# Transformer layer: gated MLA and windowed attention branches, then gated FFN

A Trainium2 kernel in raw Bass, and a series of changes to it. Each change is traced through the code, then its result is given.

The kernel computes one layer for 640 tokens, 512 prompt and 128 sample, with all engines in explicit streams ordered by semaphores whose counts run on across loops. Weights pass in numbered slots: SP loads a slot into one of four `raw` buffers, the Scalar engine copies it to `whi`, the Vector engine subtracts to get `wlo`, and the PE forms each product from three matmuls; `w_raw`, `w_hi`, `w_lo` and `w_used` count these steps. For the sixteen gate slots, `wide` writes alternating pairs of PSUM banks, a Sigmoid reads them into one half of `gate_s`, and SP stores that half to `gates_dram`. The Pool engine builds constants, splits `w_uq`, applies the rotary embedding and copies the sample tails behind the cached keys. Attention blocks, the gated branch products, the output projection and the SiLU feed-forward part follow.

## The inputs

The reference program's inputs, by name, type and shape:

~~~text
x_prompt: float32 [1, 512, 1024]
x_sample: float32 [8, 16, 1024]
cache_mla_ckv: float32 [1, 8, 128, 256]
cache_mla_kpe: float32 [1, 8, 128, 32]
cache_swa_k: float32 [1, 8, 128, 2, 64]
cache_swa_v: float32 [1, 8, 128, 2, 64]
g_pre_mix: float32 [1, 1024]
w_in: float32 [1, 1024, 3488]
g_q: float32 [1, 384]
w_uq: float32 [1, 384, 768]
g_kv: float32 [1, 256]
w_ukv: float32 [1, 256, 8, 128]
swa_sinks: float32 [1, 8]
w_branch: float32 [1, 2, 512, 1024]
w_out: float32 [1, 1024, 1024]
g_post_mix: float32 [1, 1024]
g_pre_ffn: float32 [1, 1024]
w_gate_up: float32 [1, 1024, 5632]
w_down: float32 [1, 2816, 1024]
g_post_ffn: float32 [1, 1024]
~~~

## The kernel

This version passes the check below. Parts that the changes do not touch are left out, as marked.

~~~python
from contextlib import ExitStack
import numpy as np
import concourse.bass as bass
from concourse import mybir
F32 = mybir.dt.float32
F32R = mybir.dt.float32r
BF16 = mybir.dt.bfloat16
ALU = mybir.AluOpType
ACT = mybir.ActivationFunctionType
AX_X = mybir.AxisListType.X
P = 128
D = 1024
SEQ = 512
STREAMS = 8
FRAMES = 16
PAST = 128
CHUNK = 64
TOK = SEQ + STREAMS * FRAMES
TILES = TOK // P
HALF = TOK // 2
KD = D // P
HEADS = 8
NOPE, ROPE, VDIM = 64, 32, 64
QK = NOPE + ROPE
QL, KVL = 384, 256
HD = 64
KV_HEADS = 2
MIX_COLS = 1440
IN_CHUNK = 480
DFF = 2816
KF = DFF // P
EPS = 1e-6
MLA_SCALE = QK ** -0.5
SWA_SCALE = HD ** -0.5
KEYS = PAST + FRAMES
C_KV, C_PE, C_QS, C_KS, C_VS = QL, QL + KVL, QL + KVL + ROPE, 1184, 1312
IN0, G0, G1, BR0, WO0, GU0, DN0 = 0, 12, 20, 28, 36, 44, 88
SLOTS = DN0 + KF
JOBS = (
# ... lines 40 to 46 left out
def job_engine(kind, n):
    if kind == "qlat":
        return "both"
    if kind == "ckv":
        return "dve"
    if kind == "qs":
        return "act"
    return "act" if n % 2 else "dve"
def job_counts():
    act = dve = 0
    out = []
    for kind, n in JOBS:
        who = job_engine(kind, n)
        act += who != "dve"
        dve += who != "act"
        out.append((act, dve))
    return out
JOB_COUNTS = job_counts()
BLOCKS = (
# ... lines 66 to 70 left out
def groups():
    ids, g = [], -1
    last = None
    for kind, a, _, _ in BLOCKS:
        key = (kind, 0 if kind == "swa_s" else a)
        if key != last:
            g += 1
            last = key
        ids.append(g)
    return ids
GROUP = groups()
NB = len(BLOCKS)
FIRST_OF = [n == 0 or GROUP[n - 1] != GROUP[n] for n in range(NB)]
LAST_OF = [n == NB - 1 or GROUP[n + 1] != GROUP[n] for n in range(NB)]
GROUP_KIND = {GROUP[n]: BLOCKS[n][0] for n in range(NB)}
NGROUPS = GROUP[-1] + 1
def lo_groups(upto):
    return sum(GROUP_KIND[g] != "mla_s" for g in range(upto))
def window(c):
    base = max(0, (c // 2 - 1)) * P
    return base, max(0, c - 2) * CHUNK - base, (c + 1) * CHUNK - base
def n_keys(block):
    kind, a, b, _ = block
    if kind == "swa_p":
        return window(a)[2]
    if kind == "mla_p":
        return (b + 1) * P
    return KEYS
def rope_tables():
    half = HD // 2
    inv = np.float32(10000.0) ** (-np.arange(half, dtype=np.float32) / np.float32(half))
    pos = np.concatenate([np.arange(SEQ), PAST + np.arange(STREAMS * FRAMES) % FRAMES]).astype(np.float32)
    ang = (pos[:, None] * inv[None, :].astype(np.float32)).astype(np.float32)
    shape = lambda a: np.ascontiguousarray(
        a.astype(np.float32).reshape(TILES, P, half).transpose(1, 0, 2).reshape(P, TILES * half))
    return shape(np.cos(ang)), shape(np.sin(ang))
def build_layer(nc, x_prompt, x_sample, cache_mla_ckv, cache_mla_kpe, cache_swa_k, cache_swa_v,
# ... lines 108 to 113 left out
    gates_dram = nc.dram_tensor("gates_scratch", (16, P, TOK), F32, kind="Internal").ap()
    x1_dram = nc.dram_tensor("x1_scratch", (P, TILES, D), F32, kind="Internal").ap()
# ... lines 116 to 120 left out
    def x_rows(t):
        return x_prompt[0, t * P:(t + 1) * P, :] if t < 4 else x_sample.rearrange("b t d -> (b t) d")
    def y_rows(t):
        return y_prompt[0, t * P:(t + 1) * P, :] if t < 4 else y_sample.rearrange("b t d -> (b t) d")
    SB0 = 16512
    def at(name, shape, word, dt=F32):
        return nc.alloc_sbuf_tensor_at(name, shape, dt, offset=SB0 + 4 * word)
# ... lines 128 to 155 left out
    def area(name, shape, word, dt=F32):
        return at(name, shape, 9600 + word, dt)
# ... lines 158 to 230 left out
    with ExitStack() as ctx:
        ps = ctx.enter_context(nc.psum_tensor("ps", [P, 8, 512], F32))
        def sem(name):
            return ctx.enter_context(nc.semaphore(name))
        x_in = [sem(f"x_in{t}") for t in range(TILES)]
        gpre_in, tab_in, wuq_in, wukv_in, sink_in = (sem(n) for n in ("gpre_in", "tab_in", "wuq_in", "wukv_in", "sink_in"))
        w_raw = [sem(f"w_raw{r}") for r in range(4)]
        w_hi, w_lo, w_used = sem("w_hi"), sem("w_lo"), sem("w_used")
        const_rdy, sink_rdy = sem("const_rdy"), sem("sink_rdy")
        h_ssq, h_sd, h_rs, h_norm, h_tr, h_hi_rdy = (sem(n) for n in ("h_ssq", "h_sd", "h_rs", "h_norm", "h_tr", "h_hi_rdy"))
# ... lines 241 to 243 left out
        pool_step, z_rdy, z_st, v_s_rdy = sem("pool_step"), sem("z_rdy"), sem("z_st"), sem("v_s_rdy")
        wuq_rdy, q_rdy, tails_rdy = sem("wuq_rdy"), sem("q_rdy"), sem("tails_rdy")
        g_sig = sem("g_sig")
        g_st = [sem("g_st0"), sem("g_st1")]
        job_full, job_act, job_dve = sem("job_full"), sem("job_act"), sem("job_dve")
        kpe_rdy = sem("kpe_rdy")
# ... lines 250 to 254 left out
        g_ld = [sem("g_ld0"), sem("g_ld1")]
        b_prod, b_sum, b_hi, b_lo = sem("b_prod"), sem("b_sum"), sem("b_hi"), sem("b_lo")
        wo_in, wo_mm = sem("wo_in"), sem("wo_mm")
        m_ssq, m_tot, m_sd, m_rs, m_sc, x1_rdy, x1_st = (
# ... lines 259 to 261 left out
        gpo_in, x1_in = sem("gpo_in"), sem("x1_in")
        u_silu, u_prod, u_hi, u_lo = sem("u_silu"), sem("u_prod"), sem("u_hi"), sem("u_lo")
        f_mm, f_ssq, f_tot, f_sd, f_rs, f_sc, y_rdy, y_st = (
            sem(n) for n in ("f_mm", "f_ssq", "f_tot", "f_sd", "f_rs", "f_sc", "y_rdy", "y_st"))
        block = ctx.enter_context(nc.Block())
        def job_emptied(eng, j):
            who = job_engine(*JOBS[j])
            act, dve = JOB_COUNTS[j]
            if who == "act":
                eng.wait_ge(job_act, act)
            else:
                eng.wait_ge(job_dve, dve)
        def job_index(kind, n):
            return JOBS.index((kind, n))
        def rope_out(eng, base, x1v, x2v, cosv, sinv, ta, tb, tc, td, outs):
            eng.tensor_tensor(ta, x1v, cosv, ALU.mult).then_inc(pool_step, 1)
            eng.tensor_tensor(tb, x2v, sinv, ALU.mult).then_inc(pool_step, 1)
            eng.tensor_tensor(tc, x2v, cosv, ALU.mult).then_inc(pool_step, 1)
            eng.tensor_tensor(td, x1v, sinv, ALU.mult).then_inc(pool_step, 1)
            eng.wait_ge(pool_step, base + 4)
            for part, x1o, x2o in outs:
                eng.tensor_tensor(x1o, part(ta), part(tb), ALU.subtract).then_inc(pool_step, 1)
                eng.tensor_tensor(x2o, part(tc), part(td), ALU.add).then_inc(pool_step, 1)
            eng.wait_ge(pool_step, base + 4 + 2 * len(outs))
            return base + 4 + 2 * len(outs)
        def job_copies(kind, n, bank):
            if kind == "ckv":
# ... lines 289 to 332 left out
        def _(sp):
            def load(r, src, width):
                dst = raw[:, r, 0:8 * 128] if width == 128 else raw[:, r, 0:2 * width]
                sp.dma_start(dst.rearrange("p (k n) -> p k n", n=width), src).then_inc(w_raw[r], 16)
# ... lines 337 to 347 left out
            with sp.Fori(0, 3) as it:
                for j in range(4):
                    sp.wait_ge(w_lo, it * 4 + (G0 + j + 1))
                    load(j, win_v[:, :, bass.ds(it * 512 + (MIX_COLS + (4 + j) * P), P)], P)
                    sp.wait_ge(g_sig, it * 4 + (j + 1))
                    sp.dma_start(gates_dram[bass.ds(it * 4 + j, 1)].rearrange("a p n -> (a p) n"),
                                 gate_s[:, j % 2, :]).then_inc(g_st[j % 2], 16)
            sp.wait_ge(job_full, JOBS1)
            sp.dma_start(c_ckv[:], cache_mla_ckv[0].rearrange("b s c -> s b c")).then_inc(cache_in, 16)
# ... lines 357 to 359 left out
            for j in range(4):
                sp.wait_ge(w_lo, G1 + 4 + j + 1)
                load(j, wbr_v[:, :, j * P:(j + 1) * P], P)
                sp.wait_ge(g_sig, 12 + j + 1)
                sp.dma_start(gates_dram[12 + j], gate_s[:, j % 2, :]).then_inc(g_st[j % 2], 16)
            sp.wait_ge(z_st, 16 * 24)
            sp.wait_ge(w_used, BR0)
            sp.dma_start(ckv_new[:], s_ckv[0].rearrange("b t c -> t b c")).then_inc(new_in, 16)
            sp.dma_start(v_new[:], s_v[0, :, PAST - FRAMES:PAST].rearrange("b t g d -> t b (g d)")).then_inc(new_in, 16)
            sp.wait_ge(pv_done, NB)
            sp.wait_ge(g_st[0], 16 * 8)
            sp.wait_ge(g_st[1], 16 * 8)
            gates_v = gates_dram.rearrange("(b m) p n -> m p b n", b=2)
            for m in range(2):
                sp.dma_start(gate_r[:, m], gates_v[m]).then_inc(g_ld[m], 16)
            for m in range(8):
# ... lines 376 to 380 left out
                if m < 6:
                    sp.wait_ge(b_prod, 2 * (m + 1))
                    sp.dma_start(gate_r[:, m % 2], gates_v[m + 2]).then_inc(g_ld[m % 2], 16)
            sp.wait_ge(w_used, WO0)
            sp.wait_ge(b_lo, 8)
            for t in range(TILES):
# ... lines 387 to 406 left out
            for u in range(KF - 4):
                if u == 1:
                    sp.wait_ge(w_used, DN0)
                    sp.wait_ge(x1_st, 16 * TILES)
                    sp.dma_start(x1_r[:], x1_dram).then_inc(x1_in, 16)
# ... lines 412 to 416 left out
                sp.dma_start(y_rows(t), f_t[:, t, :]).then_inc(y_st, 16)
            sp.wait_ge(y_st, 16 * TILES)
        @block.gpsimd
        def _(pool):
            pool.memset(ident[:], 0.0).then_inc(pool_step, 1)
            pool.memset(mask_q[:], 0.0).then_inc(pool_step, 1)
            pool.memset(mask_k[:], 0.0).then_inc(pool_step, 1)
            pool.memset(raw[:, :, 960:1024], 0.0).then_inc(pool_step, 1)
            pool.memset(eps_c[:], EPS).then_inc(pool_step, 1)
            pool.wait_ge(pool_step, 5)
            pool.memset(mask_q[:, 0:CHUNK], 1.0).then_inc(const_rdy, 1)
            pool.memset(mask_k[:, CHUNK:P], -1e30).then_inc(const_rdy, 1)
            pool.affine_select(out=ident[:], in_=ident[:], compare_op=ALU.not_equal, fill=1.0, base=0,
                               pattern=[[-1, P]], channel_multiplier=1).then_inc(const_rdy, 1)
            pool.wait_ge(wuq_in, 16)
            pool.tensor_copy(wuq_hi[:], wuq_raw[:]).then_inc(pool_step, 1)
            pool.wait_ge(pool_step, 6)
            pool.tensor_tensor(wuq_lo[:], wuq_raw[:], wuq_hi[:].bitcast(F32), ALU.subtract).then_inc(wuq_rdy, 1)
            pool.wait_ge(wuq_rdy, 1)
            pool.wait_ge(sink_in, 16 * 9)
            for u in range(2):
                pool.tensor_copy(sink_c[64 * u:64 * u + 64, 0:4], sink_b[64 * u:64 * u + 64, u:8:2]).then_inc(pool_step, 1)
            pool.wait_ge(pool_step, 8)
            pool.tensor_scalar(nsink_c[:, 0:5], sink_c[:, 0:5], -1.0, None, ALU.mult).then_inc(sink_rdy, 1)
            pool.wait_ge(bank_empty, 25)
            pool.wait_ge(tab_in, 16 * 4)
            pool.tensor_copy(v_s[:], z[:, :, C_VS:MIX_COLS]).then_inc(v_s_rdy, 1)
            qk = z[:, :, C_QS:C_VS].rearrange("p t (h d) -> p t h d", d=HD)
            pairs = z[:, :, C_QS:C_KS].rearrange("p t (i g d) -> p t i g d", i=4, g=2)
            qk_outs = [(lambda v, g=g: v[:, :, 4 * g:4 * g + 4, :], pairs[:, :, :, g, 0:32], pairs[:, :, :, g, 32:64])
                       for g in range(2)]
            qk_outs.append((lambda v: v[:, :, 8:10, :], qk[:, :, 8:10, 0:32], qk[:, :, 8:10, 32:64]))
            cos_b = cos_t[:].unsqueeze(2).to_broadcast([P, TILES, 10, 32])
            sin_b = sin_t[:].unsqueeze(2).to_broadcast([P, TILES, 10, 32])
            n = rope_out(pool, 8, qk[:, :, :, 0:32], qk[:, :, :, 32:64], cos_b, sin_b,
                         rope_a[:], rope_b[:], rope_c[:], rope_d[:], qk_outs)
            pe_v = z[:, :, C_PE:C_QS]
# ... lines 454 to 467 left out
            def out(dst, src):
                pool.dma_start(dst, src).then_inc(z_st, 16)
# ... lines 470 to 475 left out
            for b in range(STREAMS):
                rows = slice(b * FRAMES, (b + 1) * FRAMES)
                out(s_k[0, b, PAST - FRAMES:PAST].rearrange("s g d -> s (g d)"), z[rows, 4, C_KS:C_VS])
                out(s_v[0, b, PAST - FRAMES:PAST].rearrange("s g d -> s (g d)"), z[rows, 4, C_VS:MIX_COLS])
            out(s_k[0, :, 0:PAST - FRAMES], cache_swa_k[0, :, FRAMES:PAST])
            out(s_v[0, :, 0:PAST - FRAMES], cache_swa_v[0, :, FRAMES:PAST])
            job_emptied(pool, JOBS1 - 1)
            job_emptied(pool, JOBS1 - 2)
            cos_q = cos_t[:, :, 0:32:2].unsqueeze(2).to_broadcast([P, TILES, HEADS, 16])
            sin_q = sin_t[:, :, 0:32:2].unsqueeze(2).to_broadcast([P, TILES, HEADS, 16])
            n = rope_out(pool, n, q_t[:, :, :, NOPE:NOPE + 16], q_t[:, :, :, NOPE + 16:QK], cos_q, sin_q,
                         qro_a[:], qro_b[:], qro_c[:], qro_d[:],
                         [(lambda v: v, q_t[:, :, :, NOPE:NOPE + 16], q_t[:, :, :, NOPE + 16:QK])])
            pool.tensor_copy(eps_c[:, 1:2], eps_c[:, 0:1]).then_inc(q_rdy, 1)
            for ct in range(2):
                pool.tensor_copy(ckv_Ta[:, ct, :, PAST:KEYS],
                                 ckv_T[:, ct, SEQ:TOK].rearrange("p (b t) -> p b t", t=FRAMES)).then_inc(tails_rdy, 1)
            pool.tensor_copy(k_Ta[:, :, PAST:KEYS], ks_T[:, SEQ:TOK].rearrange("p (b t) -> p b t", t=FRAMES)).then_inc(tails_rdy, 1)
            pool.wait_ge(tails_rdy, 3)
            pool.tensor_copy(kpe_Ta[64:96, :, PAST:KEYS],
                             kpe_T[64:96, SEQ:TOK].rearrange("p (b t) -> p b t", t=FRAMES)).then_inc(tails_rdy, 1)
            pool.wait_ge(z_st, 16 * 24)
        @block.scalar
        def _(act):
            act.dma_start(gpre_b[:], g_pre_mix.to_broadcast([P, D])).then_inc(gpre_in, 16)
            act.dma_start(wuq_raw[:], w_uq[0].rearrange("(k p) n -> p k n", p=P)).then_inc(wuq_in, 16)
            act.dma_start(cos_t[:], cos_dram.rearrange("p (t c) -> p t c", t=TILES)).then_inc(tab_in, 16)
            act.dma_start(sin_t[:], sin_dram.rearrange("p (t c) -> p t c", t=TILES)).then_inc(tab_in, 16)
            act.dma_start(gq_b[:], g_q.to_broadcast([P, QL])).then_inc(tab_in, 16)
            act.dma_start(gkv_b[:], g_kv.to_broadcast([P, KVL])).then_inc(tab_in, 16)
            for k in range(2):
                act.dma_start(w_uk[:, k], w_ukv[0, k * P:(k + 1) * P, :, 0:NOPE]).then_inc(wukv_in, 16)
                act.dma_start(w_uv[:, k], w_ukv[0, k * P:(k + 1) * P, :, NOPE:NOPE + VDIM]).then_inc(wukv_in, 16)
            act.dma_start(sink_b[:], swa_sinks.to_broadcast([P, HEADS])).then_inc(sink_in, 16)
            for h in range(HEADS):
                act.dma_start(sink_c[h * FRAMES:(h + 1) * FRAMES, 4:5],
                              swa_sinks[:, h:h + 1].to_broadcast([FRAMES, 1])).then_inc(sink_in, 16)
            def split_hi(s, r, arrived):
                act.wait_ge(w_raw[r], arrived)
                act.activation(whi[:, r % 2, :], raw[:, r, :], ACT.Copy).then_inc(w_hi, 1)
            def after_slot(base, it, j):
                s = it * 4 + (base + j)
                act.wait_ge(w_used, s + 1)
                r = (base + j + 2) % 4
                split_hi(s, r, it * 16 + 16 * ((base + j + 2) // 4 + 1))
            act.wait_ge(const_rdy, 3)
            for t in range(TILES):
# ... lines 523 to 535 left out
                               ps[:, 5 + n % 3, :].rearrange("p (k n) -> p k n", k=4), ACT.Copy).then_inc(h_hi_rdy, 1)
            with act.Fori(0, 3) as it:
                for j in range(4):
                    after_slot(IN0, it, j)
            act.wait_ge(bank_empty, 25)
            for i, (lo, width) in enumerate(((0, QL), (QL, KVL))):
                for t in range(TILES):
                    if i or t:
                        act.wait_ge(z_ssq, i * TILES + t)
                    act.activation(junk_h[:, 0:width], z[:, t, lo:lo + width], ACT.Square,
                                   accum_out=ssq_z[:, i, t:t + 1]).then_inc(z_ssq, 1)
            for i, width in enumerate((QL, KVL)):
                act.wait_ge(z_ssq, 2 * TILES)
                act.activation(sd_z[:, i, 0:TILES], ssq_z[:, i, 0:TILES], ACT.Sqrt, scale=1.0 / width,
                               bias=eps_c[:, 0:1]).then_inc(z_sd, 1)
            def gates(base):
                with act.Fori(0, 2) as it:
                    for j in range(4):
                        b = 2 * (j % 2)
                        act.wait_ge(w_used, it * 4 + (base + j + 1))
                        if j >= 2:
                            act.wait_ge(g_st[j % 2], it * 32 + (base - G0) * 8 + 16)
                        act.activation(gate_s[:, j % 2, :].rearrange("p (n c) -> p n c", n=2), ps[:, b:b + 2, 0:HALF],
                                       ACT.Sigmoid).then_inc(g_sig, 1)
                        after_slot(base, it, j)
                    for u in range(2):
                        act.wait_ge(g_st[u], it * 32 + (base - G0) * 8 + 32)
            def job(j):
                kind, n = JOBS[j]
                bank = ps[:, 4 + j % 4, :]
                who = job_engine(kind, n)
                if who == "dve":
                    return
                act.wait_ge(job_full, j + 1)
                if kind == "qlat":
                    act.activation(ql_hi[:, :, n * P:(n + 1) * P], bank[:, 0:384].rearrange("p (k n) -> p k n", k=3),
                                   ACT.Copy).then_inc(job_act, 1)
                else:
                    copies = job_copies(kind, n, bank)
                    for i, (dst, src) in enumerate(copies):
                        ins = act.activation(dst, src, ACT.Copy)
                    ins.then_inc(job_act, 1)
            gates(G0)
            for j in range(JOBS1):
                job(j)
            gates(G1)
            act.wait_ge(g_st[0], 16 * 8)
            act.wait_ge(g_st[1], 16 * 8)
            for j in range(JOBS1, len(JOBS)):
                job(j)
# ... lines 586 to 620 left out
            def o_evac(k):
                g = GROUP[k]
                act.wait_ge(pv_done, k + 1)
                copies = o_copies(k, True)
                for dst, src in copies:
                    ins = act.activation(dst, src, ACT.Copy)
                ins.then_inc(o_hi, 1)
# ... lines 628 to 637 left out
            with act.Fori(0, 2) as it:
                for j in range(4):
                    after_slot(BR0, it, j)
                    act.wait_ge(b_sum, it * 4 + (j + 1))
                    act.activation(m_hi[:, bass.ds(it * 4 + j, 1), :].rearrange("p a n -> p (a n)"),
                                   mix_s[:, j % 2, :], ACT.Copy).then_inc(b_hi, 1)
            for half in range(2):
                for j in range(4):
                    after_slot(WO0 + 4 * half, 0, j)
                for t in range(TILES):
                    act.wait_ge(bank_empty, 25 + 5 * half + t + 1)
# ... lines 649 to 674 left out
            with act.Fori(0, 11) as it:
                for q in range(2):
                    after_slot(GU0, it, 2 * q)
                    act.activation(silu_s[:, q, :].rearrange("p (n c) -> p n c", n=2), ps[:, 4 * q:4 * q + 2, 0:HALF],
                                   ACT.Silu).then_inc(u_silu, 1)
                    after_slot(GU0, it, 2 * q + 1)
                    act.wait_ge(u_prod, it * 2 + (q + 1))
                    act.activation(gu_hi[:, bass.ds(it * 2 + q, 1), :].rearrange("p a n -> p (a n)"), gu_s[:, q, :],
                                   ACT.Copy).then_inc(u_hi, 1)
            for half in range(2):
                for j in range(KF // 2):
                    u = half * (KF // 2) + j
                    if u + 2 < KF:
                        act.wait_ge(w_used, DN0 + u + 1)
                        s2 = DN0 + u + 2
                        split_hi(s2, s2 % 4, 16 * (s2 // 4 + 1))
# ... lines 691 to 701 left out
        def _(pe):
            def mm3(out, left, right, first, last):
                pe.matmul(out, left[1], right[0], start=first, stop=False)
                pe.matmul(out, left[0], right[1], start=False, stop=False)
                return pe.matmul(out, left[0], right[0], start=False, stop=last)
            def wide(r, act_hi, act_lo, banks, k0, k1):
                for k in range(k0, k1):
                    for n, bank in enumerate(banks):
                        w = slice(k * P, (k + 1) * P)
                        rows = slice(n * HALF, (n + 1) * HALF)
                        ins = mm3(ps[:, bank, 0:HALF], (whi[:, r, w], wlo[:, r, w]),
                                  (act_hi[:, k - k0, rows], act_lo[:, k - k0, rows]), k == k0, k == k1 - 1)
                return ins
            def tall(s_wait, r, width, a_hi, a_lo, k0, k_last, bank_wait, mm_sem):
                pe.wait_ge(w_lo, s_wait)
                for kk in range(2):
                    k = k0 + kk
                    for t in range(TILES):
# ... lines 720 to 725 left out
                        if k == k_last and t < TILES - 1:
                            ins.then_inc(mm_sem, 1)
                ins.then_inc(w_used, 1)
            pe.wait_ge(const_rdy, 3)
            for n in range(2 * TILES):
                t, half = divmod(n, 2)
                pe.wait_ge(h_norm, t + 1)
                if n >= 3:
                    pe.wait_ge(bank_empty, n - 2)
                for k in range(4):
                    c = (4 * half + k) * P
                    ins = pe.transpose(ps[:, 5 + n % 3, k * P:(k + 1) * P], x_t[:, t, c:c + P], ident[:])
                ins.then_inc(h_tr, 1)
            pe.wait_ge(bank_empty, 2 * TILES)
            with pe.Fori(0, 3) as it:
                for j in range(4):
                    tall(it * 4 + (j + 1), j % 2, IN_CHUNK, h_hi, h_lo, 2 * j, KD - 1,
                         lambda t: pe.wait_ge(bank_empty, it * 5 + (2 * TILES - 5 + t + 1)), z_mm)
            def gates(base):
                with pe.Fori(0, 2) as it:
                    for j in range(4):
                        pe.wait_ge(w_lo, it * 4 + (base + j + 1))
                        b = 2 * (j % 2)
                        wide(j % 2, h_hi, h_lo, (b, b + 1), 0, KD).then_inc(w_used, 1)
            pe.wait_ge(bank_empty, 25)
            gates(G0)
            def job(j):
                kind, n = JOBS[j]
                bank = ps[:, 4 + j % 4, :]
                if j >= 4:
                    job_emptied(pe, j - 4)
                c = slice(n * P, (n + 1) * P)
                if kind == "qlat":
                    for i in range(3):
                        ins = pe.transpose(bank[:, i * P:(i + 1) * P], z[:, n, i * P:(i + 1) * P], ident[:])
                elif kind == "ckv":
                    for i, c0 in enumerate((C_KV, C_KV + P, C_KS)):
                        pe.transpose(bank[:, i * P:(i + 1) * P], z[:, n, c0:c0 + P], ident[:])
                    ins = pe.transpose(bank[0:32, 384:512], z[:, n, C_PE:C_QS], ident[:])
                elif kind == "qs":
                    for i in range(4):
                        c0 = C_QS + i * P
                        ins = pe.transpose(bank[:, i * P:(i + 1) * P], z[:, n, c0:c0 + P], ident[:])
                elif kind == "uq":
                    t, half = divmod(n, 2)
                    job_emptied(pe, job_index("qlat", t))
                    if n == 0:
                        pe.wait_ge(wuq_rdy, 1)
                        pe.wait_ge(z_st, 16 * 24)
                    rows = slice(t * P, (t + 1) * P)
# ... lines 776 to 821 left out
            for j in range(JOBS1, len(JOBS)):
                job(j)
            pe.wait_ge(g_sig, 16)
            for j in range(len(JOBS) - 4, len(JOBS)):
                job_emptied(pe, j)
            pe.wait_ge(kpe_rdy, 1)
            pe.wait_ge(tails_rdy, 4)
            pe.wait_ge(new_in, 32)
            pe.wait_ge(v_s_rdy, 1)
            def scores(i):
# ... lines 832 to 835 left out
                if kind == "swa_p":
                    base, lo, hi = window(a)
                    rows = slice(64 * b, 64 * b + 64)
                    ins = pe.matmul(out[:, lo:hi], qs_T[rows, a, 2 * c:2 * c + 2, :],
                                    ks_T[rows, base + lo:base + hi], start=True, stop=True)
                elif kind == "swa_s":
                    for g in range(2):
# ... lines 843 to 855 left out
            def turn(k):
                kind, a, _, _ = BLOCKS[k]
                nk = n_keys(BLOCKS[k])
                pe.wait_ge(s_norm, k + 1)
                if k >= 2:
                    pe.wait_ge(pt_rdy, k - 1)
                for i in range(-(-nk // P)):
                    n = min(P, nk - i * P)
                    ins = pe.transpose(ps[0:n, 3 + k % 2, i * P:(i + 1) * P], probs[:, k % 3, i * P:i * P + n], ident[:])
                ins.then_inc(pt_full, 1)
            def outputs(k):
# ... lines 867 to 874 left out
                if kind == "swa_p":
                    base, lo, hi = window(a)
                    pieces = []
                    for i in range(-(-hi // P)):
                        p0, p1 = max(lo - i * P, 0), min(hi - i * P, P)
                        pieces.append((base // P + i, i, p0, p1))
                    for u in range(2):
                        for n, (kt, i, p0, p1) in enumerate(pieces):
# ... lines 883 to 909 left out
                    turn(i - 2)
                if i >= 3:
                    outputs(i - 3)
            pe.wait_ge(o_hi, NGROUPS - 1)
            pe.wait_ge(o_lo, lo_groups(NGROUPS - 1))
            for h in range(HEADS):
                for ct in range(2):
                    ins = pe.matmul(ps[64 * (h % 2):64 * (h % 2) + 64, 5 + NGROUPS % 2, (h // 2) * P:(h // 2 + 1) * P],
                                    w_uv[:, ct, h, :], olat[:, ct, h, :], start=(ct == 0), stop=(ct == 1))
            ins.then_inc(pv_done, 1)
            pe.wait_ge(o_hi, NGROUPS + 1)
            pe.wait_ge(o_lo, lo_groups(NGROUPS) + 1)
            with pe.Fori(0, 2) as it:
                for j in range(4):
                    pe.wait_ge(w_lo, it * 4 + (BR0 + j + 1))
                    b = 4 * (j % 2)
                    wide(j % 2, om_hi, om_lo, (b, b + 1), 0, 4)
                    wide(j % 2, os_hi, os_lo, (b + 2, b + 3), 4, 8).then_inc(w_used, 1)
            def wo_bank(t, half):
                pe.wait_ge(bank_empty, 25 + 5 * half - 5 + t + 1)
            for half in range(2):
                for j in range(4):
                    if half == 0:
                        if j == 0:
                            pe.wait_ge(b_prod, 16)
                        pe.wait_ge(b_lo, 2 * (j + 1))
                    tall(WO0 + 4 * half + j + 1, j % 2, 512, m_hi, m_lo, 2 * j, KD - 1,
                         lambda t, half=half: wo_bank(t, half), wo_mm)
            for n in range(2 * TILES):
                t, half = divmod(n, 2)
                pe.wait_ge(h2_norm, t + 1)
                if n >= 3:
                    pe.wait_ge(bank_empty, 35 + n - 2)
                for k in range(4):
                    c = (4 * half + k) * P
                    ins = pe.transpose(ps[:, 5 + n % 3, k * P:(k + 1) * P], h2n[:, t % 2, c:c + P], ident[:])
                ins.then_inc(h2_tr, 1)
            pe.wait_ge(bank_empty, 35 + 2 * TILES)
            with pe.Fori(0, 11) as it:
                for q in range(2):
                    for i in range(2):
                        u = 2 * q + i
                        pe.wait_ge(w_lo, it * 4 + (GU0 + u + 1))
                        wide(u % 2, h2_hi, h2_lo, (2 * u, 2 * u + 1), 0, KD).then_inc(w_used, 1)
            for half in range(2):
                for j in range(KF // 2):
                    u = half * (KF // 2) + j
                    if half == 0:
                        if j == 0:
                            pe.wait_ge(u_silu, KF)
                            pe.wait_ge(u_prod, KF)
                        pe.wait_ge(u_lo, 2 * (j + 1))
                    tall(DN0 + u + 1, u % 2, 512, gu_hi, gu_lo, 2 * j, KF - 1,
                         lambda t, half=half: pe.wait_ge(bank_empty, 45 + 5 * half - 5 + t + 1), f_mm)
        @block.vector
        def _(dve):
            def split_lo(s1, r):
                dve.wait_ge(w_hi, s1)
                dve.tensor_tensor(wlo[:, r % 2, :], raw[:, r, :], whi[:, r % 2, :].bitcast(F32),
                                  ALU.subtract).then_inc(w_lo, 1)
            def after_slot(base, it, j):
                split_lo(it * 4 + (base + j + 3), (base + j + 2) % 4)
            dve.wait_ge(gpre_in, 16)
            for t in range(TILES):
# ... lines 974 to 986 left out
            with dve.Fori(0, 3) as it:
                for j in range(4):
                    if j == 3:
                        for t in range(TILES):
                            if t < TILES - 1:
                                dve.wait_ge(z_mm, it * 4 + (t + 1))
                            else:
                                dve.wait_ge(w_used, it * 4 + 4)
                            dve.tensor_copy(z[:, t, bass.ds(it * IN_CHUNK, IN_CHUNK)],
                                            ps[:, t, 0:IN_CHUNK]).then_inc(bank_empty, 1)
                    after_slot(IN0, it, j)
            for i in range(2):
                dve.wait_ge(z_sd, i + 1)
                dve.reciprocal(r_z[:, i, 0:TILES], sd_z[:, i, 0:TILES]).then_inc(z_rs, 1)
            def gates(base):
                with dve.Fori(0, 2) as it:
                    for j in range(4):
                        after_slot(base, it, j)
            def job(j):
                kind, n = JOBS[j]
                bank = ps[:, 4 + j % 4, :]
                who = job_engine(kind, n)
                if who == "act":
                    return
                if kind == "qlat":
                    dve.wait_ge(job_act, JOB_COUNTS[j][0])
                    c = slice(n * P, (n + 1) * P)
                    dve.tensor_tensor(ql_lo[:, :, c], bank[:, 0:384].rearrange("p (k n) -> p k n", k=3),
                                      ql_hi[:, :, c].bitcast(F32), ALU.subtract).then_inc(job_dve, 1)
                    return
                dve.wait_ge(job_full, j + 1)
                for dst, src in job_copies(kind, n, bank):
                    ins = dve.tensor_copy(dst, src)
                ins.then_inc(job_dve, 1)
            gates(G0)
            for j in range(JOBS1):
                job(j)
            gates(G1)
            dve.wait_ge(w_used, BR0)
            dve.tensor_copy(k_T[64:96, :, :], kpe_T[64:96, 0:SEQ].unsqueeze(1).to_broadcast([32, HEADS, SEQ])).then_inc(kpe_rdy, 1)
            for j in range(JOBS1, len(JOBS)):
# ... lines 1028 to 1065 left out
            def o_evac(k):
                g = GROUP[k]
                if GROUP_KIND[g] == "mla_s":
                    return
                dve.wait_ge(o_hi, g + 1)
                for (dst, src), (hi_part, _) in zip(o_copies(k, False), o_copies(k, True)):
                    ins = dve.tensor_tensor(dst, src, hi_part.bitcast(F32), ALU.subtract)
                ins.then_inc(o_lo, 1)
# ... lines 1074 to 1083 left out
            with dve.Fori(0, 2) as it:
                for j in range(4):
                    m = it * 4 + j
                    dve.wait_ge(w_used, it * 4 + (BR0 + j + 1))
                    dve.wait_ge(g_ld[j % 2], it * 32 + 16 * (j // 2 + 1))
                    for b, to in enumerate((mix_a, mix_b)):
                        bank = 4 * (j % 2) + 2 * b
                        dve.tensor_tensor(to[:].rearrange("p (n c) -> p n c", n=2), ps[:, bank:bank + 2, 0:HALF],
                                          gate_r[:, j % 2, b, :].rearrange("p (n c) -> p n c", n=2),
                                          ALU.mult).then_inc(b_prod, 1)
                    dve.wait_ge(b_prod, it * 8 + 2 * (j + 1))
                    dve.tensor_tensor(mix_s[:, j % 2, :], mix_a[:], mix_b[:], ALU.add).then_inc(b_sum, 1)
                    after_slot(BR0, it, j)
                    dve.wait_ge(b_hi, it * 4 + (j + 1))
                    dve.tensor_tensor(m_lo[:, bass.ds(m, 1), :].rearrange("p a n -> p (a n)"), mix_s[:, j % 2, :],
                                      m_hi[:, bass.ds(m, 1), :].rearrange("p a n -> p (a n)").bitcast(F32),
                                      ALU.subtract).then_inc(b_lo, 1)
            for half in range(2):
                for j in range(4):
                    if j == 3:
                        for t in range(TILES):
                            if t < TILES - 1:
                                dve.wait_ge(wo_mm, 4 * half + t + 1)
                            else:
                                dve.wait_ge(w_used, WO0 + 4 * half + 4)
                            dve.tensor_copy(x1[:, t, half * 512:(half + 1) * 512], ps[:, t, :]).then_inc(bank_empty, 1)
                    after_slot(WO0 + 4 * half, 0, j)
            dve.wait_ge(wo_in, 16 * (TILES + 2))
            for i in range(TILES + 2):
# ... lines 1113 to 1141 left out
            with dve.Fori(0, 11) as it:
                for q in range(2):
                    after_slot(GU0, it, 2 * q)
                    dve.wait_ge(w_used, it * 4 + (GU0 + 2 * q + 2))
                    dve.wait_ge(u_silu, it * 2 + (q + 1))
                    dve.tensor_tensor(gu_s[:, q, :].rearrange("p (n c) -> p n c", n=2), ps[:, 4 * q + 2:4 * q + 4, 0:HALF],
                                      silu_s[:, q, :].rearrange("p (n c) -> p n c", n=2), ALU.mult).then_inc(u_prod, 1)
                    after_slot(GU0, it, 2 * q + 1)
                    dve.wait_ge(u_hi, it * 2 + (q + 1))
                    f = bass.ds(it * 2 + q, 1)
# ... lines 1152 to 1154 left out
            for half in range(2):
                for j in range(KF // 2):
                    u = half * (KF // 2) + j
                    if j == KF // 2 - 1:
                        for t in range(TILES):
                            if t < TILES - 1:
                                dve.wait_ge(f_mm, 4 * half + t + 1)
                            else:
                                dve.wait_ge(w_used, DN0 + u + 1)
                            dve.tensor_copy(f_t[:, t, half * 512:(half + 1) * 512], ps[:, t, :]).then_inc(bank_empty, 1)
                    if u + 2 < KF:
# ... lines 1166 to 1181 left out
_INS = ["x_prompt", "x_sample", "cache_mla_ckv", "cache_mla_kpe", "cache_swa_k", "cache_swa_v", "g_pre_mix", "w_in",
        "g_q", "w_uq", "g_kv", "w_ukv", "swa_sinks", "w_branch", "w_out", "g_post_mix", "g_pre_ffn", "w_gate_up",
        "w_down", "g_post_ffn"]
_OUTS = [(1, SEQ, D), (STREAMS, FRAMES, D), (1, 1, SEQ, KVL), (1, 1, SEQ, ROPE), (1, 1, PAST, KV_HEADS, HD),
         (1, 1, PAST, KV_HEADS, HD), (1, STREAMS, FRAMES, KVL), (1, STREAMS, FRAMES, ROPE),
         (1, STREAMS, PAST, KV_HEADS, HD), (1, STREAMS, PAST, KV_HEADS, HD)]
def kernel(**inputs):
# ... lines 1189 to 1192 left out
    for name in _INS:
        a = np.ascontiguousarray(inputs[name])
        arrays[f"in_{name}"] = a
        args.append(nc.dram_tensor(f"in_{name}", a.shape, mybir.dt.from_np(a.dtype), kind="ExternalInput").ap())
    for i, shape in enumerate(_OUTS):
        args.append(nc.dram_tensor(f"out_{i}", shape, F32, kind="ExternalOutput").ap())
# ... lines 1199 to 1202 left out
~~~

## The check

Each version is built for the chip and then run in the instruction-level simulator with its race detector on. The run must end, and the outputs must be finite and agree with the reference within bounds. A version can fail by a data race (a PSUM bank conflict among them), a semaphore race, a deadlock, NaN or inf, wrong values, a read of memory that it has not written, or a refusal by the build. The simulator fills memory that was never written with NaN and refuses most reads of bytes that still belong to an earlier tile.

## Change 1, to the kernel above

~~~diff
--- before.py
+++ after.py
@@ -432,7 +432,6 @@
             pool.tensor_copy(wuq_hi[:], wuq_raw[:]).then_inc(pool_step, 1)
             pool.wait_ge(pool_step, 6)
             pool.tensor_tensor(wuq_lo[:], wuq_raw[:], wuq_hi[:].bitcast(F32), ALU.subtract).then_inc(wuq_rdy, 1)
-            pool.wait_ge(wuq_rdy, 1)
             pool.wait_ge(sink_in, 16 * 9)
             for u in range(2):
                 pool.tensor_copy(sink_c[64 * u:64 * u + 64, 0:4], sink_b[64 * u:64 * u + 64, u:8:2]).then_inc(pool_step, 1)
~~~

The change removes `pool.wait_ge(wuq_rdy, 1)`, so the Pool queue goes on to the sink copies without first waiting for the subtraction that writes `wuq_lo`. Two things are to be checked: whether every later write to bytes of `wuq_raw`, `wuq_hi` or `wuq_lo` is ordered after that subtraction, and whether the PE's reads of `wuq_lo` in the "uq" jobs are ordered after it.

`wuq_raw` is filled by one DMA, which `pool.wait_ge(wuq_in, 16)` covers, and `wuq_hi` by the copy that `pool.wait_ge(pool_step, 6)` covers. Behind the subtraction the Pool queue next writes `sink_c` and `nsink_c`, none of the three buffers. The subtraction increments `wuq_rdy`, and the PE stops its first "uq" job at `pe.wait_ge(wuq_rdy, 1)`. The printed lines show no break at either place.

What decides is which Q7 core touches which partitions. Cores take sixteen partitions each, counted from an instruction's first one. The subtraction covers 128, so core 4 reads 64 to 79. The `u = 1` copy reads `sink_b[64 * u:64 * u + 64, u:8:2]`, so there core 0 reads 64 to 79.

The Trainium skill (GPSIMD Engine Reference) says that consecutive Pool instructions are no barrier: each core goes on when its own share is done. `pool.wait_ge(sink_in, 16 * 9)` counts DMAs only, and `pool_step` at 6 predates the subtraction. Core 0 can enter partitions 64 to 79 while core 4 still reads them, which is a data race.

Verdict: it fails with a data race.

Result: the version failed with a data race.

~~~text
RaceCondition: Serialization hazard (Pool instruction with Q7 core 4 reading SBUF partitions 64-79 then Pool instruction with Q7 core 0 reading SBUF partitions 64-79): the earlier instruction is Pool instruction #15 and engine Pool is only synchronized with Pool instructions through #14 when the current instruction issues; two Q7 cores both reading, or both writing, the same 16 SBUF partitions at the same time can corrupt data and hang the Pool engine (seen on trn2 hardware). Make the Pool engine wait for the earlier instruction's completion before it issues the current one.
Earlier instruction:
[cut]
~~~

## Change 2, to the kernel above

~~~diff
--- before.py
+++ after.py
@@ -551,15 +551,11 @@
             def gates(base):
                 with act.Fori(0, 2) as it:
                     for j in range(4):
+                        after_slot(base, it, j)
                         b = 2 * (j % 2)
-                        act.wait_ge(w_used, it * 4 + (base + j + 1))
-                        if j >= 2:
-                            act.wait_ge(g_st[j % 2], it * 32 + (base - G0) * 8 + 16)
                         act.activation(gate_s[:, j % 2, :].rearrange("p (n c) -> p n c", n=2), ps[:, b:b + 2, 0:HALF],
                                        ACT.Sigmoid).then_inc(g_sig, 1)
-                        after_slot(base, it, j)
-                    for u in range(2):
-                        act.wait_ge(g_st[u], it * 32 + (base - G0) * 8 + 32)
+                        act.wait_ge(g_st[(j + 1) % 2], it * 32 + (base - G0) * 8 + 16 * ((j - 1) // 2 + 1))
             def job(j):
                 kind, n = JOBS[j]
                 bank = ps[:, 4 + j % 4, :]
@@ -747,6 +743,7 @@
                         pe.wait_ge(w_lo, it * 4 + (base + j + 1))
                         b = 2 * (j % 2)
                         wide(j % 2, h_hi, h_lo, (b, b + 1), 0, KD).then_inc(w_used, 1)
+                        pe.wait_ge(g_sig, it * 4 + (base - G0 + j))
             pe.wait_ge(bank_empty, 25)
             gates(G0)
             def job(j):
~~~

The change moves `after_slot` ahead of the Sigmoid in the Scalar `gates`, replaces its `g_st` waits with one per slot, and adds a `g_sig` wait to the PE's `gates`. Two things are to be checked: whether each Sigmoid's read of its `ps` banks ends before `wide` rewrites them, and whether each half of `gate_s` is stored before a Sigmoid overwrites it.

Number the gate slots k = `it * 4 + (base - G0 + j)`, 0 to 15 over both calls. With `b = 2 * (j % 2)`, slot k + 1 reuses the two banks of slot k - 1. Between them the PE passes `pe.wait_ge(g_sig, it * 4 + (base - G0 + j))`, which after slot k asks for k. Each Sigmoid adds one and the Scalar queue is strict FIFO, so k means that Sigmoids 0 to k - 1 have finished reading. Sigmoid k - 1 needs `wide` k - 1, the store of slot k - 3 and, for the split ahead of it, the load of slot k + 1, which SP issues on the `w_lo` of slot k - 3; it needs no later matmul. `after_slot` keeps the `w_used` wait, so each Sigmoid still follows its own `wide`.

Sigmoid j fills half `j % 2`, and its store adds 16 to `g_st[j % 2]`. Above `it * 32 + (base - G0) * 8`, the wait after Sigmoid j asks the other half for 0, 16, 16, 32. At j = 1, 2, 3 that is the store of slot j - 1; at j = 0 it is every earlier odd store, 32 per trip and 64 per call. Sigmoid j + 1 overwrites exactly that half, so each half is stored first.

Verdict: it passes the check.

Result: the version passed the check.

## Change 3, on top of change 2

~~~diff
--- before.py
+++ after.py
@@ -743,7 +743,6 @@
                         pe.wait_ge(w_lo, it * 4 + (base + j + 1))
                         b = 2 * (j % 2)
                         wide(j % 2, h_hi, h_lo, (b, b + 1), 0, KD).then_inc(w_used, 1)
-                        pe.wait_ge(g_sig, it * 4 + (base - G0 + j))
             pe.wait_ge(bank_empty, 25)
             gates(G0)
             def job(j):
~~~

The change removes the `g_sig` wait that follows each `wide` in the PE's `gates`, leaving the `w_lo` wait before each slot. Two things are to be checked: whether each Sigmoid's read of its `ps` banks is ordered before the `wide` two slots later writes them, and whether `pe.wait_ge(g_sig, 16)` orders the last Sigmoid reads before `scores` reuses those banks.

In the version it starts from, the Scalar `gates` runs `after_slot` first and the Sigmoid second. For the first slot, `base` is 12 and j is 0: `after_slot` waits for `w_used` at 13 and splits weight slot 14, and the Sigmoid that reads banks 0 and 1 is queued behind that split. The Vector `split_lo` waits for `w_hi` at 12 + 0 + 3 = 15, which the split gives, and brings `w_lo` to 15. Slot j = 2 has `b` = 0 again, and the PE's one wait before it is `w_lo` at 12 + 2 + 1 = 15.

So that `wide` may write banks 0 and 1 once the split is done, while the Sigmoid behind the split is still reading them. The Trainium skill (PSUM — Partial Sum Buffer) says that the hardware does not arbitrate two engines in one bank and quadrant.

Two calls of two trips of four Sigmoids give 16 increments, so `pe.wait_ge(g_sig, 16)` does order every Sigmoid before `scores`. It comes after the gate loops, too late for the third slot, where the data race lies.

Verdict: it fails with a data race.

Result: the version failed with a data race.

~~~text
PsumBankConflict: PSUM bank conflict (core 0): PE WRITE(ps) and the earlier Activation READ(ps) both use PSUM bank 0, partitions 0-31, and nothing orders them: the earlier instruction is Activation instruction #67 and engine PE is only synchronized with Activation instructions through #66. Two engines may not access one 2048-byte PSUM bank within the same 32-partition quadrant at the same time, reads included and whether or not their bytes overlap (here partitions 0-127 on Activation and 0-127 on PE): the bank is one single-ported RAM per partition and the hardware does not arbitrate. On trn2 the NEFF runs to completion and NRT reports TRAINIUM_NC_ERROR_TYPE_PSUM_COLLISION (NRT_EXEC_COMPLETED_WITH_ERR, code 1004), a colliding read can return corrupted data and a colliding Activation or DVE write is mostly dropped; measured for every pairing of a PE write, an Activation read or write and a DVE read or write in one block, clean across quadrants and across banks. Order the two with a semaphore wait, or put them on different banks. (neuron-cc's scheduler fences such pairs, in a pass concourse does not run; Tile serializes the accesses to each PSUM bank.)
[cut]
~~~

## Change 4, to the kernel above

~~~diff
--- before.py
+++ after.py
@@ -747,6 +747,7 @@
                         pe.wait_ge(w_lo, it * 4 + (base + j + 1))
                         b = 2 * (j % 2)
                         wide(j % 2, h_hi, h_lo, (b, b + 1), 0, KD).then_inc(w_used, 1)
+                        pe.wait_ge(g_sig, it * 4 + (base - G0 + j))
             pe.wait_ge(bank_empty, 25)
             gates(G0)
             def job(j):
@@ -925,6 +926,7 @@
                     b = 4 * (j % 2)
                     wide(j % 2, om_hi, om_lo, (b, b + 1), 0, 4)
                     wide(j % 2, os_hi, os_lo, (b + 2, b + 3), 4, 8).then_inc(w_used, 1)
+                    pe.wait_ge(b_prod, it * 8 + 2 * j)
             def wo_bank(t, half):
                 pe.wait_ge(bank_empty, 25 + 5 * half - 5 + t + 1)
             for half in range(2):
@@ -951,6 +953,8 @@
                         u = 2 * q + i
                         pe.wait_ge(w_lo, it * 4 + (GU0 + u + 1))
                         wide(u % 2, h2_hi, h2_lo, (2 * u, 2 * u + 1), 0, KD).then_inc(w_used, 1)
+                    pe.wait_ge(u_silu, it * 2 + q)
+                    pe.wait_ge(u_prod, it * 2 + q)
             for half in range(2):
                 for j in range(KF // 2):
                     u = half * (KF // 2) + j
~~~

The change adds PE waits after `wide` in three loops, on `g_sig` in `gates`, on `b_prod` in the branch loop, and on `u_silu` and `u_prod` in the gate-up loop. Two things are to be checked: whether each awaited count can be reached without a matmul the PE has yet to issue, and whether each threshold matches its semaphore's running count across `it` and `base`.

After gate slot k = `it * 4 + (base - G0 + j)` the PE asks `g_sig` for k, so for Sigmoid k - 1. That Sigmoid waits for `w_used` from `wide` k - 1; the split ahead of it is of slot k, whose `w_lo` the PE has already awaited. Stores ahead of it go up to slot k - 2, which SP issues on `g_sig` at k - 1. After branch slot m the PE asks `b_prod` for 2m: the products of slot m - 1, which need `w_used` from slot m - 1. After gate-up pair p it asks for p: the Silu and product of pair p - 1, behind splits up to the first slot of pair p. No count needs a matmul still to be issued.

`g_sig` gains one per slot, four per trip and eight per call, and `base - G0` is 0 or 8; the highest threshold is 15 of 16. `b_prod` gains two per slot, eight per trip; the highest is 14 of 16. `u_silu` and `u_prod` gain two per trip; the highest is 21 of 22. The thresholds match, and the diff removes no wait.

Verdict: it passes the check.

Result: the version passed the check.
